# A change to a kernel

A Trainium2 kernel in Tile. Each change is traced through the code before it is run; then its result is given, and at the end why.

## The inputs

From the reference program:

~~~python
D_MODEL = 1024
BATCH = 1
SEQ = 256
DEPTH = 1
HEAD_DIM = D_MODEL // 16
GLA_HEADS = 4
GLA_DK = HEAD_DIM // 2
GLA_DV = HEAD_DIM
GLA_GATE_RANK = 16
GLA_GATE_TAU = 16.0
GLA_CHUNK = 64
CONV_CH = 4 * HEAD_DIM
CONV_GROUPS = 4
CONV_WIDTH = 31
DIFF_HEADS = 4
DIFF_D = HEAD_DIM
Q_BLOCK = 128
D_MIX = GLA_HEADS * GLA_DV + CONV_CH + DIFF_HEADS * 2 * DIFF_D
IN_SPLITS = (GLA_HEADS * GLA_DK, GLA_HEADS * GLA_DK, GLA_HEADS * GLA_DV, GLA_GATE_RANK,
             GLA_HEADS * GLA_DV, 2 * CONV_CH, DIFF_HEADS * 2 * DIFF_D,
             DIFF_HEADS * 2 * DIFF_D, DIFF_HEADS * 2 * DIFF_D)
N_IN = sum(IN_SPLITS)
N_GROUPS = 4
EXPERTS_PER_GROUP = 4
N_EXPERTS = N_GROUPS * EXPERTS_PER_GROUP
TOP_K = 2
D_EXPERT = D_MODEL // 4
EPS = 1e-6
DEPTH_2 = 2
HEAD_DIM_2 = D_MODEL // 16
NSA_HEADS = 8
NSA_KV_GROUPS = 2
FOX_HEADS = 4
MOBA_HEADS = 4
MIX_WIDTH = (NSA_HEADS + FOX_HEADS + MOBA_HEADS) * HEAD_DIM_2
ROPE_DIM = HEAD_DIM_2 // 4
ROPE_THETA = 500000.0
CMP_LEN = 32
def setup_inputs(seed=0):
    out = dict(first_inputs(seed))
    for name, value in second_inputs(seed + 1).items():
        if name != "x":
            out[name + "_2"] = value
    return out
def setup_inputs(seed=0):
    import zlib
    import numpy as np
    out = dict(_drawn_inputs(seed))
    spreads = {}
    factors = {'gla_norm_g': 5.258,
     'conv_norm_g': 5.446,
     'conv_norm_b': 8.0,
     'diff_qnorm_g': 2.752,
     'diff_knorm_g': 2.942,
     'diff_lq2': 8.0,
     'diff_subln_g': 2.906,
     'router_group_b': 6.696,
     'router_expert_b': 7.85,
     'norm_g_2': 3.64,
     'b_ada_2': 6.119,
     'fox_fbias_2': 64.0,
     'cmp_pos_2': 7.072}
    for name, (base, spread) in spreads.items():
        noise = np.random.default_rng([zlib.crc32(name.encode()), seed]).standard_normal(out[name].shape)
        drawn = base * np.exp(spread * noise) if base else spread * noise
        out[name] = __import__('jax').numpy.asarray(drawn.astype(out[name].dtype))
    for name, factor in factors.items():
        out[name] = (out[name] * factor).astype(out[name].dtype)
    return out
~~~

## The kernel

This version passes the check below. Parts that the changes do not touch are left out, as marked.

~~~python
import math
from contextlib import ExitStack
import numpy as np
import concourse.bacc as bacc
import concourse.bass as bass
import concourse.tile as tile
from concourse import mybir
F32 = mybir.dt.float32
F32R = mybir.dt.float32r
BF = mybir.dt.bfloat16
I32 = mybir.dt.int32
U8 = mybir.dt.uint8
AF = mybir.ActivationFunctionType
OP = mybir.AluOpType
AX = mybir.AxisListType
PSUM = bass.MemoryType.PSUM
P = 128
S = 256
D = 1024
NC = 8
ADW = 512
HOLD = (1, 6)
FOX = 1
ADA1 = (10, 6)
ADA = ((1, 10, 0, 1, 6, 4, 12, 3), (2, 6, 7, 2, 8, 4, 8, 0))
DSPLIT = 512
RINGS = (4, 5)
DFF = 2816
NFF = DFF // P
EPS = 1e-6
NEG = -1e30
LAM_INIT = 0.8 - 0.6 * math.exp(0.0)
def _t_pieces(w, cols):
    w = w[:, cols]
    n = w.shape[1] // 256
    return np.ascontiguousarray(w.reshape(NC, P, n, 2, P).transpose(2, 1, 0, 3, 4)).reshape(n, P, 2048)
def _n_pieces(w, cols, per):
    w = w[:, cols]
    n = w.shape[1]
    return np.ascontiguousarray(w.reshape(NC // per, per, P, n).transpose(0, 2, 1, 3)).reshape(NC // per, P, per * n)
def _pc(v):
    v = np.asarray(v).reshape(-1, P)
    return v.T
def _rep(v, n):
    return np.tile(np.asarray(v).reshape(-1), n).reshape(-1, P).T
def _pad128(v):
    v = np.asarray(v).reshape(-1)
    o = np.zeros((P, 1), v.dtype)
    o[: v.size, 0] = v
    return o
VEC = {}
def _vec_layout():
    off = 0
    for name, n in (
        ("mix_g", 8), ("ffn_g", 8), ("norm2", 48), ("final_g", 8), ("b_ada", 144), ("c", 8),
        ("conv_w", 62), ("conv_b", 2), ("conv_g", 2), ("conv_nb", 2), ("qg", 1), ("kg", 1),
        ("subln", 4), ("gla_g", 2), ("lam", 4), ("foxb", 8), ("pos", 64), ("rbr", 20),
    ):
        VEC[name] = (off, n)
        off += n
    return off
NVEC = _vec_layout()
def _constants():
    k = {}
    i = np.arange(P)
    f = np.float32
    k["blk"] = (i[:, None] // 64 == i[None, :] // 64).astype(f)
    k["ident"] = np.eye(P, dtype=f)
    k["mask"] = np.where(i[None, :] > i[:, None], NEG, 0.0).astype(f)
    sets = np.zeros((9, P, P), f)
    tt = i[:, None]
    ii = i[None, :]
    sets[0] = (tt > ii)
    for n in range(7):
        s = 64 >> n
        mid = ii // (2 * s) * 2 * s + s
        sets[1 + n] = np.where(ii >= mid, (tt >= mid) & (tt <= ii), (tt > ii) & (tt < mid))
    sets[8] = (tt <= ii)
    k["gsets"] = np.ascontiguousarray(sets.transpose(1, 0, 2)).reshape(P, 9 * P) * f(1 / 16)
    m = np.zeros((7, P, P), bool)
    jj, iq = i[:, None], i[None, :]
    for n in range(7):
        s = 64 >> n
        m[n] = (jj // (2 * s) == iq // (2 * s)) & (jj % (2 * s) < s) & (iq % (2 * s) >= s)
    k["gmask"] = np.ascontiguousarray(m.transpose(1, 0, 2)).reshape(P, 7 * P).astype(f)
    k["tri"] = np.concatenate([-(jj <= iq).astype(f), -np.ones((P, P), f)], axis=1)
    sel = np.zeros((P, 4, P), f)
    for h in range(4):
        sel[h:96:32, h] = 1
    k["sel"] = sel.reshape(P, 4 * P)
    ch, col = i // 16, i % 16
    t = np.arange(S)
    cm = np.where((col[None, :] < 15) & (16 * col[None, :] + 31 <= t[:, None]), 0.0, NEG).astype(f)[:, :16]
    k["cmask"] = np.ascontiguousarray(cm.reshape(2, P, 16).transpose(1, 0, 2)).reshape(P, 32)
    comb = np.zeros((P, 32), f)
    for j in range(4):
        for w in range(32):
            if w % 16 < 15:
                comb[32 * j + w, w] = 1
                comb[32 * j + 15, w] = 1
    k["comb"] = comb
    vb = np.zeros((P, 4, 2), f)
    for p in range(P):
        vb[p, p // 32, (p % 32) // 16] = 1
    k["vbm"] = vb.reshape(P, 8)
    k["iota"] = np.tile(np.arange(128, dtype=f) - 4095, (P, 1))
    k["base"] = np.tile(np.concatenate([np.arange(4, dtype=f), np.arange(4, dtype=f) - 1]), (P, 1))
    k["idx"] = np.tile(np.array([4.0, 3.0, 2.0, 1.0], f), (P, 2))
    inv = np.array([1065353216, 1044812719, 1025116360, 1005516622, 985226530, 965724408, 945754308, 925697959],
                   np.uint32).view(f)
    k["inv"] = np.tile(inv, (P, 2))
    k["blob"] = np.concatenate([k.pop(n) for n in BLOB], axis=1)
    return k
BLOB = {}
NBLOB = 0
for _n, _w in (("ident", 128), ("blk", 128), ("tri", 256), ("idx", 8), ("base", 8), ("inv", 16)):
    BLOB[_n] = (NBLOB, _w)
    NBLOB += _w
_IN_OFF = np.cumsum([0, 128, 128, 256, 16, 256, 512, 512, 512, 512])
_IN2 = {}
_o = 0
for _n, _w in (("q", 512), ("kc", 128), ("vc", 128), ("ks", 128), ("vs", 128), ("kw", 128), ("vw", 128), ("gate", 24),
               ("fq", 256), ("fk", 256), ("fv", 256), ("ff", 4), ("mq", 256), ("mk", 256), ("mv", 256)):
    _IN2[_n] = np.arange(_o, _o + _w)
    _o += _w
_QPERM = np.concatenate([np.arange(64) + 64 * (g * 4 + r) for r in range(4) for g in range(2)])
def prepare(inp):
    a = {k: np.asarray(v) for k, v in inp.items()}
    o = {}
    o["xT"] = np.ascontiguousarray(a["x"][0].T.reshape(NC, P, S).transpose(1, 0, 2)).reshape(P, NC * S)
    gq, gk, gv, glr, og, cu, dq, dk, dv = [np.arange(_IN_OFF[i], _IN_OFF[i + 1]) for i in range(9)]
    w = a["w_in"][0]
    o["w1t"] = _t_pieces(w, np.concatenate([cu, gq, gk, og]))
    o["w1n"] = np.concatenate([_n_pieces(w, c, 4) for c in (dq, dk, dv)])
    o["w1gv"] = _n_pieces(w, np.concatenate([gv, glr]), 4)
    wo = a["w_out"][0]
    o["w1o"] = _t_pieces(np.concatenate([wo[:256], wo[512:], wo[256:512]], axis=0), np.arange(D))
    o["gw"] = np.concatenate([a["gla_gate_w"][0], a["gla_gate_b"]], axis=0)
    rw = np.concatenate([a["router_group_w"][0], a["router_expert_w"][0]], axis=1)
    o["rw"] = np.ascontiguousarray(rw.reshape(NC, P, 20).transpose(1, 0, 2)).reshape(P, 160)
    gu = np.concatenate([a["expert_w_gate"][0], a["expert_w_up"][0]], axis=2)
    o["egu"] = np.ascontiguousarray(gu.reshape(16, 2, 4, P, 512).transpose(0, 1, 3, 2, 4)).reshape(32, P, 2048)
    o["edn"] = np.ascontiguousarray(a["expert_w_down"][0].reshape(16, 2, P, D).transpose(0, 2, 1, 3)).reshape(16, P, 2048)
    o["grep"] = np.ascontiguousarray(np.tile(a["ffn_norm_g"], (P, 1)))
    f32 = np.float32
    lam = np.concatenate([_pad128(a[n]) for n in ("diff_lq1", "diff_lk1", "diff_lq2", "diff_lk2")], axis=1)
    rb = np.tile(np.concatenate([a["router_group_b"][0], a["router_expert_b"][0]])[None], (P, 1))
    cp = a["cmp_pos_2"].reshape(2, 2, 16, 2, 64).transpose(3, 4, 0, 1, 2).reshape(P, 64)
    cw = a["conv_w"][0].reshape(31, 2, P).transpose(2, 1, 0).reshape(P, 62)
    vec = [
        _pc(a["mix_norm_g"]), _pc(a["ffn_norm_g"]), _pc(a["norm_g_2"]), _pc(a["final_g_2"]), _pc(a["b_ada_2"]),
        _pc(a["c_2"]), cw, _pc(a["conv_b"]), _pc(a["conv_norm_g"]), _pc(a["conv_norm_b"]),
        _rep(a["diff_qnorm_g"], 2), _rep(a["diff_knorm_g"], 2), np.tile(a["diff_subln_g"][0][:, None], (1, 4)),
        _rep(a["gla_norm_g"], 4), lam, np.tile(a["fox_fbias_2"].reshape(1, 8), (P, 1)), cp, rb,
    ]
    o["vec"] = np.ascontiguousarray(np.concatenate(vec, axis=1))
    assert o["vec"].shape == (P, NVEC) and o["vec"].dtype == f32
    o["posi"] = np.ascontiguousarray(a["positions_2"].reshape(2, P).T)
    c2 = _IN2
    n2 = [c2["q"][_QPERM], np.concatenate([c2["kc"], c2["ks"], c2["kw"]]), np.concatenate([c2["mq"], c2["mk"]]),
          np.concatenate([c2["vc"], c2["vs"], c2["vw"], c2["gate"], c2["ff"]]), np.concatenate([c2["fv"], c2["mv"]])]
    for l in range(2):
        w = a["w_in_2"][l]
        for i, c in enumerate(n2):
            o[f"w2n{i}_{l}"] = _n_pieces(w, c, 4)
        o[f"w2t_{l}"] = _t_pieces(w, np.concatenate([c2["fq"], c2["fk"]]))
        o[f"cw1_{l}"] = np.ascontiguousarray(
            a["cmp_w1_2"][l].reshape(2, 2, 8, P, 256).transpose(0, 1, 3, 2, 4)).reshape(4, P, 2048)
        o[f"cw2_{l}"] = np.ascontiguousarray(
            a["cmp_w2_2"][l].reshape(2, 2, P, 64).transpose(2, 0, 1, 3)).reshape(P, 256)
        wo = a["w_out_2"][l]
        o[f"w2o_{l}"] = _t_pieces(np.concatenate([wo[:512][_QPERM], wo[512:]], axis=0), np.arange(D))
        wa = a["w_ada_2"][l].reshape(NC, P, 18, 512)
        o[f"wada_{l}"] = np.ascontiguousarray(
            wa[:, :, :16].reshape(NC, P, 4, 2048).transpose(2, 0, 1, 3)).reshape(32, P, 2048)
        o[f"wadb_{l}"] = np.ascontiguousarray(
            wa[:, :, 16:].reshape(4, 2, P, 1024).transpose(0, 2, 1, 3)).reshape(4, P, 2048)
        for f in range(2):
            w13 = a["ffn_w13_2"][l, f].reshape(NC, P, 2, NFF, P).transpose(3, 1, 0, 2, 4)
            o[f"w13_{l}{f}"] = np.ascontiguousarray(w13).reshape(NFF, P, 2048)
            w2 = a["ffn_w2_2"][l, f].reshape(2, 11, P, NC, P).transpose(3, 0, 2, 1, 4)
            o[f"w2_{l}{f}"] = np.ascontiguousarray(w2).reshape(16, P, 1408)
    for n, v in _constants().items():
        o["k_" + n] = v
    return o
class Net:
    def __init__(self, nc, tc, ap, out, es):
        self.nc, self.tc, self.ap, self.out = nc, tc, ap, out
        self.n = 0
        self.es = es
        pool = lambda name, bufs, **k: es.enter_context(tc.tile_pool(name=name, bufs=bufs, **k))
        self.ps_pool = pool("ps", 2, space=PSUM)
        self.kp = pool("const", 1)
        self.w_es = es.enter_context(ExitStack())
        self.rings(4, 4)
        self.hl_p = pool("hl", 1)
        self.x_p = pool("x", 1)
        self.wk = pool("wk", 5)
        self.sm = pool("sm", 3)
        self.m1_es = ExitStack()
        self.m1_p = self.m1_es.enter_context(tc.tile_pool(name="m1const", bufs=1))
        self.es = es
        self.ar_es = ExitStack()
        self.tab = None
        self.nsplit = 1000
        self.loaded = []
        self.ada_at = 0
        self.ada_acc = self.ada_sum = None
        self.tog = 0
        self.cyc = 0
    def rings(self, raw, split):
        self.w_es.close()
        pool = lambda name, bufs: self.w_es.enter_context(self.tc.tile_pool(name=self.nm(name), bufs=bufs, side="right"))
        self.raw_p, self.hi_p, self.lo_p = pool("raw", raw), pool("hi", split), pool("lo", split)
    def nm(self, s):
        self.n += 1
        return f"{s}_{self.n}"
    def t(self, pool, shape, dt=F32, tag="t", bufs=None):
        k = {} if bufs is None else {"bufs": bufs}
        return pool.tile(shape, dt, tag=tag, name=self.nm(tag), **k)
    def ps(self, ring="a"):
        if ring == "x":
            ring = "ddeeaa"[self.cyc % 6]
            self.cyc += 1
        return self.t(self.ps_pool, [P, 512], F32, "ps" + ring, bufs=1 if ring in "nm" else 2)
    def phase(self, name):
        es = ExitStack()
        mp = es.enter_context(self.tc.tile_pool(name=name, bufs=1))
        return es, lambda shape, tag, bufs=1, dt=F32: self.t(mp, shape, dt, tag, bufs)
    def w256(self):
        return self.t(self.wk, [P, 256], F32, "w256")
    def w512(self):
        return self.t(self.wk, [P, 512], F32, "w512", bufs=4)
    def small(self, n, tag=None):
        tag = tag or f"s{n}"
        return self.t(self.sm, [P, n], F32, tag)
    def raw(self):
        return self.t(self.raw_p, [P, NC * 258], F32, "raw")
    def piece(self, dram, nk, wid, raw=None):
        nc = self.nc
        if raw is None and self.loaded:
            raw, step = self.loaded.pop(0)
            return self.split(raw, nk, wid, step)
        if raw is None:
            raw = self.raw()
        nc.sync.dma_start(raw[:, :nk * wid], dram)
        return self.split(raw, nk, wid)
    def split(self, raw, nk, wid, step=1024):
# ... lines 249 to 252 left out
        for k0 in range(0, nk, per):
            k1 = min(nk, k0 + per)
            F = (k1 - k0) * wid
# ... lines 256 to 261 left out
            self.nsplit += 1
            for f in range(0, F, DSPLIT):
                g = min(F, f + DSPLIT)
                ins = nc.vector.tensor_tensor(lo[:, f:g], src[:, f:g], hi[:, f:g].bitcast(F32), OP.subtract)
                if HOLD[0] < self.nsplit <= HOLD[1]:
# ... lines 267 to 298 left out
    def pair(self, dram, hl, ring="d", one=False):
        pss = [self.ps(ring), self.ps(ring)]
        self.mm_t(pss, self.piece(dram, NC, 256), 256, P, hl, 0, True, True, one)
        return pss
    def halfB(self, ps, M=P, scale=1.0):
        tb = self.w256()
        self.nc.scalar.activation(tb[:M], ps[:M, 256:512], AF.Copy, scale=scale)
        return tb
    def put_hl(self, hl, c, h32, shift=None):
        nc = self.nc
        if shift is None:
            nc.scalar.activation(hl[:, c, 0, :], h32, AF.Copy)
            nc.vector.tensor_tensor(hl[:, c, 1, :], h32, hl[:, c, 0, :].bitcast(F32), OP.subtract)
        else:
            nc.scalar.activation(hl[:, c, 0, :], h32, AF.Identity, bias=shift)
            nc.vector.scalar_tensor_tensor(hl[:, c, 1, :], h32, shift, hl[:, c, 0, :].bitcast(F32), OP.add, OP.subtract)
    def hl(self):
        return self.t(self.hl_p, [P, NC, 2, 256], F32R, "hl")
    def cp(self, out, in_):
        self.tog ^= 1
        if self.tog:
            self.nc.scalar.activation(out, in_, AF.Copy)
        else:
            self.nc.vector.tensor_copy(out, in_)
    def setup(self):
        nc = self.nc
        self.XT = self.x_p.tile([P, NC, S], F32, name="XT")
        xs = self.ap["xT"].rearrange("p (c s) -> p c s", c=NC)
        raw = self.raw()
# ... lines 328 to 333 left out
        self.vec = self.kp.tile([P, NVEC], F32, name="vec")
        nc.scalar.dma_start(self.vec, self.ap["vec"])
        self.eps = self.kp.tile([P, 1], F32, name="eps")
        nc.vector.memset(self.eps, EPS)
        nc.vector.memset(self.const("ones", [P, P], F32), 1.0)
    def setup_consts(self):
        nc = self.nc
        blob = self.kp.tile([P, NBLOB], F32, name="blob")
# ... lines 342 to 344 left out
        self.k["gsets"] = self.m1_p.tile([P, 9 * P], F32, name="k_gsets")
# ... lines 346 to 362 left out
    def const(self, name, shape, dt):
        self.k[name] = (self.m1_p if name[:2] == "gm" else self.kp).tile(shape, dt, name="k_" + name)
        return self.k[name]
    def mark(self, s):
        pass
    def v(self, name, i=0, n=1):
        o = VEC[name][0]
        return self.vec[:, o + i:o + i + n]
# ... lines 371 to 388 left out
    def sum_sq(self, m):
        nc = self.nc
        if m == 0:
            self.nps = self.ps("n")
        sq = self.w512()
        nc.scalar.activation(sq, self.XT[:, m:m + 2, :].rearrange("p a b -> p (a b)"), AF.Square)
        for e in range(2):
            nc.tensor.matmul(self.nps[:, :256], self.k["ones"], sq[:, 256 * e:256 * e + 256], start=(m + e == 0),
                             stop=(m + e == NC - 1))
    def rstd(self, ps, scale, out=None):
        nc = self.nc
        r = self.w256()
        self.act(r, ps, AF.Ln, bias=self.eps, scale=scale)
        q = self.w256() if out is None else out
        self.act(q, r, AF.Exp, scale=-0.5)
        return q
    def act(self, *a, **k):
        ins = self.nc.scalar.activation(*a, **k)
        if self.tab is not None and self.tab[0] is self.nc.cur_bb:
            self.after(ins, self.tab[1])
            self.tab[2].append(ins)
    def after(self, ins, prev):
        self.tc.add_manual_dep(ins.ins, prev.ins.name, mybir.DependencyInfo(
            mybir.DependencyClass.NoSync, mybir.DependencyReason.DATA), reason="activation table")
    def halves(self, product, prev=None):
        return self.together(2, lambda h: product(1 - h), prev)
    def together(self, n, product, prev=None):
        for i in range(n):
            with ExitStack() as es:
                if i:
                    es.enter_context(self.tc.high_priority())
                ins = product(i)
            if prev is not None:
                self.after(ins, prev)
            prev = ins
        return prev
    def table(self, name):
        ins = self.tc.keep_in_program_order(self.nc.scalar.preload_act_table_set(name))
        if self.tab is not None and self.tab[0] is self.nc.cur_bb:
            for p in [self.tab[1]] + self.tab[2]:
                self.after(ins, p)
        self.tab = (self.nc.cur_bb, ins, [])
    def norm(self, gs, shift=None):
        r = self.rstd(self.nps[:, :256], 1.0 / D)
        hl = self.hl()
        self.normalize(hl, r, gs, shift)
        return hl
    def normalize(self, hl, r, gs, shift=None):
        nc = self.nc
        for c in range(NC):
            h = self.w256()
            nc.vector.scalar_tensor_tensor(h, self.XT[:, c, :], gs[:, c:c + 1], r, OP.mult, OP.mult)
            self.put_hl(hl, c, h, None if shift is None else shift[:, c:c + 1])
# ... lines 442 to 463 left out
    def newton(self, x, n):
        nc = self.nc
        y = self.small(n, f"ny{n}")
        t = self.small(n, f"nt{n}")
        nc.vector.tensor_scalar(y.bitcast(I32), x.bitcast(I32), -0.5, 1597463007.0, OP.mult, OP.add)
        for _ in range(4):
            nc.vector.tensor_tensor(t, y, y, OP.mult)
            nc.vector.scalar_tensor_tensor(t, t, -0.5, x, OP.mult, OP.mult)
            nc.vector.scalar_tensor_tensor(y, t, 1.5, y, OP.add, OP.mult)
        return y
    def log_sigmoid(self, out, L, n, T):
        nc = self.nc
        m = self.w256()[:, :n]
        nc.vector.scalar_tensor_tensor(m, L, -1.0, L, OP.mult, OP.min)
        self.act(m, m, AF.Exp)
        self.act(m, m, AF.Ln, bias=1.0)
        nc.vector.scalar_tensor_tensor(out, L, 0.0, m, OP.min, OP.subtract)
    def resid(self, ps, m, gate=None, one=False):
        nc = self.nc
        x = self.XT[:, m, :]
        g = 1.0 if gate is None else gate[:, m:m + 1]
        if not one:
            tb = self.halfB(ps, scale=g)
        nc.vector.scalar_tensor_tensor(x, ps[:, 0:256], g, x, OP.mult, OP.add)
        if not one:
            nc.vector.tensor_tensor(x, x, tb, OP.add)
    def out_proj(self, dram, hl, gate=None, after=None, early=None):
        for j in range(4):
            one = j == 3
            for a, ps in enumerate(self.pair(dram[j], hl, "x", one)):
                m = 2 * j + a
                self.resid(ps, m, gate, one)
                after(m) if after else self.add_sq(m, 2)
                if early:
                    early(m)
# ... lines 499 to 513 left out
    def ff_early(self, dram, raw=None):
# ... lines 515 to 534 left out
    def ff_joined(self, hT, pss, r):
        nc = self.nc
        u, v, b = self.w256(), self.w256(), self.small(2, "ffb")
        for a, (t, ps) in enumerate(zip((u, v), pss)):
            nc.vector.tensor_copy(b[:, a:a + 1], ps[:, 256:257])
            nc.vector.tensor_tensor(t, ps[:, 0:256], r, OP.mult)
        self.act(u, u, AF.Silu, bias=b[:, 0:1])
        nc.vector.scalar_tensor_tensor(v, v, b[:, 1:2], u, OP.add, OP.mult)
        self.put_hl(hT, 0, v)
    def ff_out(self, hT, dram, gate, after, gs=None):
# ... lines 545 to 561 left out
        hl = self.hl()
# ... lines 563 to 588 left out
        def end():
            es2.close()
            es.close()
            self.ada_pool(2)
            self.second_consts()
        self.moe_end = end
    def second_consts(self):
        m2 = self.es.enter_context(self.tc.tile_pool(name="m2const", bufs=1))
        tmp = self.w512()
        self.nc.sync.dma_start(tmp, self.ap["k_sel"])
        self.k["selb"] = m2.tile([P, 512], BF, name="k_selb")
        self.nc.vector.tensor_copy(self.k["selb"], tmp)
        for n in ("cmask", "comb", "vbm"):
            self.k[n] = m2.tile(list(self.ap["k_" + n].shape), F32, name="k_" + n)
            self.nc.sync.dma_start(self.k[n], self.ap["k_" + n])
# ... lines 604 to 611 left out
        ps = self.ps("n")
# ... lines 613 to 627 left out
        def evac(u, ps, sc=1.0):
            tb = self.halfB(ps, scale=sc)
            nc.vector.scalar_tensor_tensor(u, ps[:, 0:256], sc, tb, OP.mult, OP.add)
            nc.vector.tensor_tensor(u, u, r, OP.mult)
        def scaled(out, ps, t):
            self.tog ^= 1
            if self.tog:
                nc.scalar.activation(out, ps, AF.Copy, scale=rn[:, t:t + 1])
            else:
                nc.vector.tensor_scalar(out, ps, rn[:, t:t + 1], None, OP.mult)
        av = []
        for a, ps in enumerate(first):
# ... lines 640 to 642 left out
        for a, ps in enumerate(self.pair(self.ap["w1t"][1], hl)):
# ... lines 644 to 648 left out
        for a, ps in enumerate(self.pair(self.ap["w1t"][3], hl)):
# ... lines 650 to 671 left out
        for a, ps in enumerate(self.pair(self.ap["w1t"][2], hl)):
# ... lines 673 to 691 left out
        def normed(y, sq, kind, sc):
            pm = self.ps("a")
            nc.tensor.matmul(pm, self.k[kind], sq, start=True, stop=True)
            r = self.w512()
            self.act(r, pm, AF.Ln, bias=self.eps, scale=sc)
            self.act(r, r, AF.Exp, scale=-0.5)
            y = y.rearrange("p a b -> p (a b)")
            nc.vector.tensor_tensor(y, y, r, OP.mult)
        def put2(c, y):
            nc.scalar.activation(mix[:, c:c + 2, 0, :], y, AF.Copy)
            nc.vector.tensor_tensor(mix[:, c:c + 2, 1, :], y, mix[:, c:c + 2, 0, :].bitcast(F32), OP.subtract)
# ... lines 703 to 733 left out
    def gla(self, T, lr, gw, qk, gv, sog):
# ... lines 735 to 739 left out
        L = self.w256()
# ... lines 741 to 743 left out
        EX = T([P, 8, 256], "gEX")
# ... lines 745 to 759 left out
        SA, SX = T([P, 8, P], "gSA"), T([P, 4, P], "gSX")
# ... lines 761 to 879 left out
    def mask_pair(self, p0, p1):
        nc, mb = self.nc, self.k["maskb"]
        nc.tensor.matmul(p0[:, 0:256], self.k["identb"], mb[:, 0:256], start=False, stop=True, skip_group_check=True)
        nc.tensor.matmul(p1.rearrange("p (e k) -> p e k", e=2)[:, :, P:256], self.k["identb"],
                         mb[:, 0:256].rearrange("p (e k) -> p e k", e=2), start=False, stop=True, skip_group_check=True)
    def neg_max(self, p0, p1):
        nc = self.nc
        n0, n1 = self.small(2, "n0"), self.small(2, "n1")
        nc.vector.tensor_reduce(n0, p0[:, 0:256].rearrange("p (e k) -> p e k", e=2), AX.X, OP.max, negate=True)
        nc.vector.tensor_reduce(n1, p1.rearrange("p (e k) -> p e k", e=2), AX.X, OP.max, negate=True)
        return n0, n1
    def prob_t(self, w0, w1):
        nc = self.nc
        pt = self.ps("e")
        nc.tensor.transpose(pt[:, 0:P], w0, self.k["ident"])
        nc.tensor.transpose(pt[:, P:256], w1[:, 0:P], self.k["ident"])
        nc.tensor.transpose(pt[:, 256:384], w1[:, P:256], self.k["ident"])
        aT = self.w512()
        self.cp(aT[:, 0:384], pt[:, 0:384])
        return aT
    def rope_tables(self):
        nc = self.nc
        pi = self.kp.tile([P, 2], I32, name="posi")
        nc.scalar.dma_start(pi, self.ap["posi"])
        pf = self.kp.tile([P, 2], F32, name="posf")
        nc.vector.tensor_copy(pf, pi)
        self.cos = self.kp.tile([P, 2, 16], F32, name="cosr")
        self.sin = self.kp.tile([P, 2, 16], F32, name="sinr")
# ... lines 908 to 934 left out
    def ada_setup(self):
        nc = self.nc
        ca = self.kp.tile([P, 8], F32, name="cact")
        self.act(ca, self.v("c", 0, 8), AF.Silu)
        self.cact = self.kp.tile([P, 8, 32], F32, name="cact32")
        nc.vector.tensor_copy(self.cact, ca[:, :, None].to_broadcast([P, 8, 32]))
        self.mod = [self.kp.tile([P, 72], F32, name=f"mod{l}") for l in range(2)]
        self.gs = [self.kp.tile([P, 24], F32, name=f"gs{l}") for l in range(2)]
    def ada_pool(self, bufs=0):
        self.ar_es.close()
        if bufs:
            self.ar_p = self.ar_es.enter_context(self.tc.tile_pool(name=self.nm("adaraw"), bufs=bufs, side="right"))
    def ada(self, n, acc=None):
        for _ in range(n):
            if self.ada_at < 80:
                self.ada_step(self.ada_at // 40, self.ada_at % 40 // 8, self.ada_at % 8, acc)
                self.ada_at += 1
    def ada_mm(self, lhsT, rhs, nj, stop):
        if self.ada_acc is None:
            self.ada_acc, start = self.ps("m"), True
        else:
            start = False
        n = 128 * nj
        self.together(4, lambda j: self.nc.tensor.matmul(
            self.ada_acc[32 * j:32 * j + 32, :n], lhsT, rhs[:, n * j:n * j + n], start=start, stop=stop,
            tile_position=(0, 32 * j)))
    def ada_flush(self, stop=False):
        if self.ada_sum is not None:
            acc, nj = self.ada_sum
            self.ada_mm(self.k["ones"][:, 0:32], acc, nj, stop)
            self.ada_sum = None
# ... lines 966 to 974 left out
        raw = self.ada_raw[:, o:o + 512 * nj]
# ... lines 976 to 1015 left out
        hl = self.norm(*sub(1))
# ... lines 1017 to 1028 left out
    def ffn_phase(self, l, f, n):
        es, T = self.phase(f"ffn{l}{f}")
        hT = T([P, NFF, 2, 256], "hT", 1, F32R)
        return es, hT, T([P, 2048], "acc") if n and self.ada_at < 80 else None
# ... lines 1033 to 1041 left out
        hl = self.xg[:, :, :, 0:256] if len(self.xg.shape) == 4 else self.hl()
# ... lines 1043 to 1054 left out
    def rope(self, Q, nh, t):
        nc = self.nc
        t1 = self.t(self.wk, [P, 8, 16], F32, "rp1", bufs=2)
        t2 = self.t(self.wk, [P, 8, 16], F32, "rp2", bufs=2)
        cs = self.cos[:, t, None, :].to_broadcast([P, nh, 16])
        nc.vector.tensor_tensor(t1[:, :nh], Q[:, :, 0:16], cs, OP.mult)
        for a in range(2):
            sn = self.sin[:, t, None, 8 * a:8 * a + 8].to_broadcast([P, nh, 8])
            nc.vector.tensor_tensor(t2[:, :nh, 8 * a:8 * a + 8], Q[:, :, 8 - 8 * a:16 - 8 * a], sn, OP.mult)
        nc.vector.tensor_tensor(Q[:, :, 0:16], t1[:, :nh], t2[:, :nh], OP.add)
    def nat(self, dram, n, hl):
        pq = [self.ps("d"), self.ps("d")]
        for j in range(2):
            self.mm_n(pq, self.piece(dram[j], 4, n), n, hl, 4 * j, j == 0, j == 1)
        return pq
    def heads_t(self, src, dst, ring):
        nc = self.nc
        for rp in range(2):
            pt = self.ps(ring)
            for r in range(2):
                for t in range(2):
                    o = (2 * rp + r) * P
                    nc.tensor.transpose(pt[:, r * 256 + t * P:r * 256 + t * P + P], src[:, t, o:o + P], self.k["ident"])
            self.cp(dst[:, 2 * rp:2 * rp + 2, :].rearrange("p a b -> p (a b)"), pt)
# ... lines 1079 to 1122 left out
        def fox_qk(j):
            for a, ps in enumerate(self.pair(ap[f"w2t_{l}"][j], hl)):
                sc = 0.125 if j == 0 else 1.0
                tb = self.halfB(ps, scale=sc)
                nc.vector.scalar_tensor_tensor(fT[:, j, a, :], ps[:, 0:256], sc, tb, OP.mult, OP.add)
# ... lines 1128 to 1182 left out
    def compressed(self, l, T, kn, vn, qT, sg, po):
# ... lines 1184 to 1215 left out
        H = self.w512()
# ... lines 1217 to 1236 left out
        KB = T([P, 2, 2, 16], "KB", 1, F32R)
# ... lines 1238 to 1248 left out
        VB = self.w512().rearrange("p (h d) -> p h d", h=8)
# ... lines 1250 to 1257 left out
        SC = T([P, 2, 8, 16], "SC")
# ... lines 1259 to 1345 left out
        sel = self.k["selb"].rearrange("p (h q) -> p h q", h=4)
        pw = {}
        su = T([P, 4, 2], "su2", 2)
        w0s = T([P, 2, 2, P], "aP0", 3)
        pms, pr = [[self.ps(ring), self.ps(ring)] for ring in "ae"], None
        for e in range(2):
            for i, (q, n) in enumerate(((0, P), (P, 256))):
                pr = self.halves(lambda hb: nc.tensor.matmul(
                    pms[hb][i][:, e * n:e * n + n], qT[64 * hb:64 * hb + 64, e, q:q + P], kT[64 * hb:64 * hb + 64, ko + e, 0:n],
                    start=(e == 0), stop=False, skip_group_check=True), pr)
        for hb in range(2):
            p0, p1 = pms[hb]
            if NB is not None:
                for e in range(2):
                    for p, n in ((p0, P), (p1, 256)):
                        nc.tensor.matmul(p[:, e * n:e * n + n], sel[0:96, 2 * e + hb, :], NB[0:96, 0:n], start=False, stop=False,
                                         skip_group_check=True)
            self.mask_pair(p0, p1)
            n0, n1 = self.neg_max(p0, p1)
            w1s = T([P, 2, 256], "aP1", 6)
            for e in range(2):
                h = 2 * e + hb
                w0, w1 = w0s[:, hb, e], w1s[:, e]
                self.act(w0, p0[:, e * P:e * P + P], AF.Exp, bias=n0[:, e:e + 1], accum_out=su[:, h, 0:1])
                self.act(w1, p1[:, e * 256:e * 256 + 256], AF.Exp, bias=n1[:, e:e + 1], accum_out=su[:, h, 1:2])
                pw[h] = (w0, w1)
        suf = su.rearrange("p a b -> p (a b)")
        nc.vector.reciprocal(suf, suf)
        for e in range(2):
            po = self.ps("n")
            pTs = []
            for hb in range(2):
                h = 2 * e + hb
                w0, w1 = pw[h]
                nc.vector.tensor_scalar(w0, w0, su[:, h, 0:1], None, OP.mult)
                nc.vector.tensor_scalar(w1, w1, su[:, h, 1:2], None, OP.mult)
                pTs.append(self.prob_t(w0, w1))
            for t in range(2):
                self.halves(lambda hb: nc.tensor.matmul(
                    po[64 * hb:64 * hb + 64, t * P:256], v[:, t, vo + 64 * (2 * e + hb):vo + 64 * (2 * e + hb) + 64],
                    pTs[hb][:, 256 * t:256 + P * t], start=(t == 0), stop=(t == 1), tile_position=(0, 64 * hb)))
            self.put_hl(mix, c0 + e, po[:, 0:256])
    def final(self):
        nc = self.nc
        r = self.rstd(self.nps[:, :256], 1.0 / D)
        g = self.v("final_g", 0, 8)
        for c in range(NC):
            nc.scalar.activation(self.XT[:, c, :], self.XT[:, c, :], AF.Copy, scale=g[:, c:c + 1])
        ov = self.out.rearrange("p (c s) -> p c s", c=NC)
        c = 0
        for n in (1, 1, 2, 2, 2):
            x = self.XT[:, c:c + n]
            nc.vector.tensor_tensor(x, x, r[:, None, :].to_broadcast([P, n, 256]), OP.mult)
            nc.sync.dma_start(ov[:, c:c + n], x)
            c += n
    def run(self):
        self.setup()
        self.first_block()
        for l in range(2):
            self.layer(l)
        self.ada_pool()
        self.final()
class Moe:
    def __init__(self, net, T):
        self.net, self.T, self.T0 = net, T, T
        nc = net.nc
        self.grep = T([P, 2 * D], "m8", 4)[:, :D]
        nc.sync.dma_start(self.grep, net.ap["grep"])
        self.hh, self.hw = T([P, 2, D], "m8", 4, F32R), T([P, 2, D], "m8", 4, F32R)
        self.iota = T([P, 128], "iota")
        nc.sync.dma_start(self.iota, net.ap["k_iota"][:, 0:128])
        self.ssp = T([P, 2, 4], "ssp")
        self.psr = net.ps("n")
        rw = T([P, NC, 20], "rw")
        nc.sync.dma_start(rw.rearrange("p a b -> p (a b)"), net.ap["rw"])
        nc.vector.tensor_tensor(rw, rw, net.v("ffn_g", 0, 8)[:, :, None].to_broadcast([P, NC, 20]), OP.mult)
        self.rw = rw
        self.pt = None
        self.loaded = {}
    def token_rows(self, m):
        net, nc = self.net, self.net.nc
        if m % 2 == 0:
            self.pt = net.ps("e")
        for t in range(2):
            x = net.XT[:, m, t * P:(t + 1) * P]
            nc.tensor.matmul(self.psr[:, 20 * t:20 * t + 20], x, self.rw[:, m, :], start=(m == 0 and t == 0),
                             stop=(m == NC - 1), skip_group_check=True)
            o = t * 256 + (m % 2) * P
            nc.tensor.transpose(self.pt[:, o:o + P], x, net.k["ident"])
        if m % 2:
            j = m // 2
            sl = slice(j * 256, j * 256 + 256)
            pt = self.pt.rearrange("p (t d) -> p t d", t=2)
            for t in range(2):
                nc.scalar.activation(net.w256(), pt[:, t], AF.Square, accum_out=self.ssp[:, t, j:j + 1])
            h = net.w512().rearrange("p (t d) -> p t d", t=2)
            nc.vector.tensor_tensor(h, pt, self.grep[:, None, sl].to_broadcast([P, 2, 256]), OP.mult)
            nc.scalar.activation(self.hh[:, :, sl], h, AF.Copy)
            nc.vector.tensor_tensor(self.hw[:, :, sl], h, self.hh[:, :, sl].bitcast(F32), OP.subtract)
    def route(self):
        net, nc, T = self.net, self.net.nc, self.T0
        V = nc.vector
        s = lambda *n, dt=F32: T([P, 2, *n], net.nm("r"), 1, dt)
        B = lambda a, n=4: a.to_broadcast([P, 2, n])
        idx = net.k["idx"].rearrange("p (t e) -> p t e", t=2)
        ss = T([P, 2], "rss")
        V.tensor_reduce(ss, self.ssp, AX.X, OP.add)
        net.act(ss, ss, AF.Ln, bias=net.eps, scale=1.0 / D)
        self.ep = s(5)
        self.rs = self.ep[:, :, 4]
        net.act(self.rs, ss, AF.Exp, scale=-0.5)
        lg = s(20)
        for t in range(2):
            V.scalar_tensor_tensor(lg[:, t], self.psr[:, 20 * t:20 * t + 20], self.rs[:, t:t + 1],
                                   net.v("rbr", 0, 20), OP.mult, OP.add)
        gl, el = lg[:, :, 0:4], lg[:, :, 4:20].rearrange("p t (g e) -> p t g e", g=4)
        def first_max(src, m=None):
            if m is None:
                m = s(1)
                V.tensor_reduce(m, src, AX.X, OP.max)
            oh, k = s(4), s(1)
            V.tensor_tensor(oh, src, B(m), OP.is_equal)
            V.tensor_tensor(oh, oh, idx, OP.mult)
            V.tensor_reduce(k, oh, AX.X, OP.max)
            V.tensor_tensor(oh, idx, B(k), OP.is_equal)
            return m, oh, k
        gm, goh, gk = first_max(gl)
        gob = s(4, dt=BF)
        V.tensor_copy(gob, goh)
        ones = net.k["onesb"]
        pk = net.ps("n")
        for t in range(2):
            nc.tensor.matmul(pk[:, 60:64], ones, gob[:, t, :], start=(t == 0), stop=(t == 1))
        ix, gi = idx[:, 0], self.net.k["base"]
        cm, b, sm = T([P, 1], "cm"), T([P, 1], "cb"), T([P, 1], "csm")
        oh = T([P, 4], "coh")
        V.tensor_reduce(cm, pk[:, 60:64], AX.X, OP.max)
        V.scalar_tensor_tensor(oh, pk[:, 60:64], cm, ix, OP.is_equal, OP.mult)
        V.tensor_reduce(sm, oh, AX.X, OP.max)
        V.tensor_scalar(b, sm, -1.0, 4.0, OP.mult, OP.add)
        qf = T([P, 4], "qf")
        V.scalar_tensor_tensor(qf, gi[:, 4:8], b, gi[:, 4:8], OP.is_ge, OP.add)
        V.tensor_copy(qf[:, 0:1], b)
        order = T([P, 4], "order", 1, I32)
        V.tensor_copy(order, qf)
        self.experts = T([P, 16], "experts", 1, I32)
        load = lambda i: nc.values_load(order[0:1, i:i + 1], engines=(mybir.EngineType.SP,), min_val=0, max_val=3)
        self.order = [load(0)]
        self.order += [load(i) for i in range(1, 4)]
        for j in range(2):
            net.loaded.append((self.raw(0, 0, j), 1024))
        self.loaded = {k: self.raw(*k) for k in ((1, 0, 0), (1, 1, 0), (1, 0, 1), (1, 1, 1))}
        seg, se = s(4, 4), s(4)
        V.tensor_tensor(seg, el, goh[:, :, :, None].to_broadcast([P, 2, 4, 4]), OP.mult)
        V.tensor_reduce(se, seg.rearrange("p t g e -> p t e g"), AX.X, OP.add)
        em, o1, _ = first_max(se)
        d = s(2, 4)
        V.tensor_tensor(d[:, :, 0], se, B(em), OP.subtract)
        V.tensor_tensor(d[:, :, 1], gl, B(gm), OP.subtract)
        net.act(d, d, AF.Exp)
        ep = d[:, :, 0]
        e2 = s(4)
        V.scalar_tensor_tensor(e2, o1, -4.0, ep, OP.mult, OP.add)
        _, o2, _ = first_max(e2)
        V.tensor_tensor(o1, o1, o2, OP.add)
        cho = s(4, 4, dt=BF)
        V.tensor_tensor(cho, goh[:, :, :, None].to_broadcast([P, 2, 4, 4]), o1[:, :, None, :].to_broadcast([P, 2, 4, 4]), OP.mult)
        tri = net.k["trib"]
        c0, c1 = (cho[:, t].rearrange("p g e -> p (g e)") for t in range(2))
        nc.tensor.matmul(pk[:, 0:16], tri[:, 0:P], c0, start=True, stop=True)
        nc.tensor.matmul(pk[:, 16:32], tri[:, P:256], c0, start=True, stop=False)
        nc.tensor.matmul(pk[:, 16:32], tri[:, 0:P], c1, start=False, stop=True)
        nc.tensor.matmul(pk[:, 32:48], ones, c0, start=True, stop=False)
        nc.tensor.matmul(pk[:, 32:48], ones, c1, start=False, stop=True)
        kf, rk, big = T([P, 4], "kf"), s(4), T([P, 4], "big")
        V.tensor_scalar(kf, qf, -1.0, 4.0, OP.mult, OP.add)
        V.tensor_tensor(rk, kf[:, None, :].to_broadcast([P, 2, 4]), B(gk), OP.is_equal)
        V.tensor_scalar(big, gi[:, 0:4], b, 64.0, OP.is_equal, OP.mult)
        pl, place = s(4, 4), s(4)
        V.tensor_tensor(pl, pk[:, 0:32].rearrange("p (t g e) -> p t g e", t=2, g=4), cho, OP.mult)
        V.tensor_reduce(place, pl.rearrange("p t g e -> p t e g"), AX.X, OP.add)
        sl = s(4)
        V.scalar_tensor_tensor(sl, o1, -4096.0, place, OP.mult, OP.subtract)
        self.slot = s(4, 4)
        V.tensor_tensor(self.slot, rk[:, :, :, None].to_broadcast([P, 2, 4, 4]), sl[:, :, None, :].to_broadcast([P, 2, 4, 4]), OP.mult)
        V.scalar_tensor_tensor(self.experts.rearrange("p (r e) -> p r e", r=4), qf[:, :, None].to_broadcast([P, 4, 4]), 4.0,
                               gi[:, None, 0:4].to_broadcast([P, 4, 4]), OP.mult, OP.add)
        ov = T([P, 4, 4], "ov")
        V.tensor_tensor(ov, pk[:, 32:48].rearrange("p (g e) -> p g e", g=4), big[:, :, None].to_broadcast([P, 4, 4]), OP.subtract)
        V.tensor_reduce(sm, ov, AX.XY, OP.max)
        self.more = T([P, 1], "more", 1, I32)
        V.tensor_scalar(self.more, sm, 64.5, None, OP.is_gt)
        V.tensor_tensor(ep, ep, o1, OP.mult)
        qs = s(2)
        V.tensor_reduce(qs, d, AX.X, OP.add)
        f = s(1)
        V.tensor_tensor(f, qs[:, :, 0:1], qs[:, :, 1:2], OP.mult)
        V.reciprocal(f, f)
        V.tensor_tensor(self.ep[:, :, 0:4], ep, B(f), OP.mult)
    TILES = [(0, (e,)) for e in range(4)] + [(r, (2 * q, 2 * q + 1)) for r in range(1, 4) for q in range(2)]
    WORK = (0, 4, 1, 5, 2, 6, 3, 7, 8, 9)
    def weights(self, r, e, j):
        if j == 2:
            return self.net.ap["edn"][bass.ds(self.order[r] * 4 + e, 1)].rearrange("a p n -> (a p) n")
        return self.net.ap["egu"][bass.ds(self.order[r] * 8 + (2 * e + j), 1)].rearrange("a p n -> (a p) n")
    def raw(self, r, e, j):
        if (r, e, j) in self.loaded:
            return self.loaded.pop((r, e, j))
        raw = self.net.raw()[:, 0:2048]
        self.net.nc.sync.dma_start(raw, self.weights(r, e, j))
        return raw
    def slots(self, t, r, e, n, slot, out):
        self.net.nc.vector.tensor_scalar(out, self.iota[:, :n], slot[:, t, r, e:e + 1], None, OP.is_equal)
    def slot_gates(self, lhsT, tiles):
        net, nc = self.net, self.net.nc
        n = len(tiles)
        ps = net.ps("n")
        ep = self.T([P, 2, 2, 5], "ep2", 1, F32R)
        nc.vector.tensor_copy(ep[:, :, 0], self.ep)
        nc.vector.tensor_tensor(ep[:, :, 1], self.ep, ep[:, :, 0].bitcast(F32), OP.subtract)
        for g in range(n):
            for t in range(2):
                nc.tensor.matmul(ps[:, 10 * g:10 * g + 10], lhsT(t, g), ep[:, t].rearrange("p a c -> p (a c)"), start=(t == 0),
                                 stop=(t == 1))
        gs = self.T([P, n, 2], f"gs{n}")
        lo = self.T([P, n, 5], "gslo")
        pv = ps[:, 0:10 * n].rearrange("p (n a c) -> p n a c", a=2, c=5)
        nc.vector.tensor_copy(lo, pv[:, :, 1])
        nc.vector.tensor_tensor(lo, lo, pv[:, :, 0], OP.add)
        pv = lo
        nc.vector.tensor_copy(gs[:, :, 1], pv[:, :, 4])
        for g, (r, es) in enumerate(tiles):
            for h, e in enumerate(es):
                p = slice(64 * h, 64 * h + P // len(es))
                nc.vector.tensor_tensor(gs[p, g, 0:1], pv[p, g, e:e + 1], gs[p, g, 1:2], OP.mult)
        return gs
    def split_in(self, e, xh, xl):
        net, nc = self.net, self.net.nc
        pg = net.ps("d")
        for j in range(2):
            for hi, lo, ks in net.piece(self.weights(0, e, j), 4, 512):
                for i, k in enumerate(ks):
                    c = 4 * j + k
                    wh, wl = hi[:, 512 * i:512 * i + 512], lo[:, 512 * i:512 * i + 512]
                    nc.tensor.matmul(pg, xh(c), wh, start=(c == 0), stop=False)
                    nc.tensor.matmul(pg, xh(c), wl, start=False, stop=False)
                    nc.tensor.matmul(pg, xl(c), wh, start=False, stop=(c == NC - 1))
        return pg
    def hidden(self, pg, gs):
        net, nc = self.net, self.net.nc
        s, hd = net.w256(), net.w256()
        net.act(s, pg[:, 0:256], AF.Silu, scale=gs[:, 1:2])
        nc.vector.scalar_tensor_tensor(hd, s, gs[:, 0:1], pg[:, 256:512], OP.mult, OP.mult)
        pt = net.ps("m")
        for k in range(2):
            nc.tensor.transpose(pt[:, k * P:(k + 1) * P], hd[:, k * P:(k + 1) * P], net.k["ident"])
        return pt
    def split_out(self, e, pg, gs):
        net, nc = self.net, self.net.nc
        pt = self.hidden(pg, gs)
        hT = self.T([P, 2, 256], "ehT", 2, F32R)
        nc.scalar.activation(hT[:, 0, :], pt[:, 0:256], AF.Copy)
        nc.vector.tensor_tensor(hT[:, 1, :], pt[:, 0:256], hT[:, 0, :].bitcast(F32), OP.subtract)
        y = [net.ps("e"), net.ps("e")]
        for hi, lo, ks in net.piece(self.weights(0, e, 2), 2, 1024):
            k = ks[0]
            th, tl = hT[:, 0, k * P:(k + 1) * P], hT[:, 1, k * P:(k + 1) * P]
            for b in range(2):
                wh, wl = hi[:, 512 * b:512 * b + 512], lo[:, 512 * b:512 * b + 512]
                nc.tensor.matmul(y[b], th, wh, start=(k == 0), stop=False)
                nc.tensor.matmul(y[b], th, wl, start=False, stop=False)
                nc.tensor.matmul(y[b], tl, wh, start=False, stop=(k == 1))
        return y
    def whole(self, out, lhsT, rhs, es, start, stop):
        nc = self.net.nc
        if len(es) == 1:
            nc.tensor.matmul(out, lhsT, rhs(0), start=start, stop=stop)
            return
        p = lambda h: slice(64 * h, 64 * h + 64)
        self.net.halves(lambda h: nc.tensor.matmul(out[p(h)], lhsT[:, p(h)], rhs(h), start=start, stop=stop,
                                                   tile_position=(0, 64 * h)))
    def whole_in(self, r, es, x, raws=None):
        pg = self.net.ps("d")
        for j in range(2):
            raw = [self.raw(r, e, j) if raws is None else raws(h, r, e, j) for h, e in enumerate(es)]
            for k in range(4):
                c = 4 * j + k
                self.whole(pg, x(c), lambda h: raw[h][:, 512 * k:512 * k + 512], es, c == 0, c == NC - 1)
        return pg
    def whole_out(self, r, es, pg, gs, raws=None):
        net, nc = self.net, self.net.nc
        pt = self.hidden(pg, gs)
        hT = self.T([P, 256], "ehf", 2)
        nc.scalar.activation(hT, pt[:, 0:256], AF.Copy)
        y = [net.ps("e"), net.ps("e")]
        raw = [self.raw(r, e, 2) if raws is None else raws(h, r, e, 2) for h, e in enumerate(es)]
        for k in range(2):
            for b in range(2):
                o = 1024 * k + 512 * b
                self.whole(y[b], hT[:, k * P:(k + 1) * P], lambda h: raw[h][:, o:o + 512], es, k == 0, k == 1)
        return y
    def rows_out(self, y, yo):
        nc = self.net.nc
        for b in range(2):
            yv = y[b].rearrange("p (a s) -> p a s", a=2)
            hi, lo = yo[:, 0, 2 * b:2 * b + 2], yo[:, 1, 2 * b:2 * b + 2]
            nc.scalar.activation(hi, yv, AF.Copy)
            nc.vector.tensor_tensor(lo, yv, hi.bitcast(F32), OP.subtract)
        return yo
    def tokens(self, pm, ring="m"):
        net, nc = self.net, self.net.nc
        pt = net.ps(ring)
        for t in range(2):
            nc.tensor.transpose(pt[:, t * P:t * P + P], pm(t).bitcast(F32), net.k["ident"])
        PT = self.T([P, 256], "PT", 2, F32R)
        nc.scalar.activation(PT, pt[:, 0:256], AF.Copy)
        return PT
    def scatter(self, y, PT, rings, after=None):
        net, nc = self.net, self.net.nc
        pss = [net.ps(r) for r in rings]
        n = len(rings)
        for m0 in range(0, 4, n):
            if m0:
                pss = [net.ps(r) for r in rings]
            for k, ps in enumerate(pss):
                for e in range(2):
                    for i in range(2):
                        nc.tensor.matmul(ps[:, 256 * e:256 * e + 256], y[:, i, m0 + k, e * P:(e + 1) * P], PT,
                                         start=(e == 0 and i == 0), stop=(i == 1), skip_group_check=True)
            for k, ps in enumerate(pss):
                m = 2 * (m0 + k)
                x = net.XT[:, m:m + 2, :].rearrange("p a b -> p (a b)")
                nc.vector.tensor_tensor(x, ps, x, OP.add)
                if after:
                    after(m)
    def run(self):
        net, nc, T = self.net, self.net.nc, self.T
        net.mark("route")
        self.route()
        hh, hw = self.hh, self.hw
        Pm = self.T0([P, 2, 1280], "Pm", 1, F32R)
        for t in range(2):
            for e in range(4):
                self.slots(t, 0, e, P, self.slot, Pm[:, t, e * P:(e + 1) * P])
        net.mark("ovf")
        more = nc.values_load(self.more[0:1, 0:1], min_val=0, max_val=1)
        with net.tc.If(more > 0, preferred_fallthrough_block=True):
            self.further()
        net.tc.no_sync_barrier()
        net.mark("gather")
        xs = (net.t(net.hl_p, [P, NC, 512], F32R, "hl"), T([P, NC, 514], "xl", 1, F32R))
        for c in range(NC):
            for src, dst in zip((hh, hw), xs):
                pg = net.ps("x")
                for t in range(2):
                    nc.tensor.matmul(pg, src[:, t, c * P:(c + 1) * P], Pm[:, t, 0:512], start=(t == 0), stop=(t == 1))
                if c % 2 or dst is xs[0]:
                    nc.scalar.activation(dst[:, c, 0:512], pg, AF.Copy)
                else:
                    nc.vector.tensor_copy(dst[:, c, 0:512], pg)
        for t in range(2):
            nc.vector.tensor_tensor(Pm[:, t, 512:].rearrange("p (c n) -> p c n", n=64),
                                    self.iota[:, None, :64].to_broadcast([P, 12, 64]),
                                    self.slot[:, t, 1:4].rearrange("p r e -> p (r e)")[:, :, None].to_broadcast([P, 12, 64]),
                                    OP.is_equal)
        gs = self.slot_gates(lambda t, g: Pm[:, t, g * P:(g + 1) * P], self.TILES)
        net.table("silu_and_others")
        def gathered(r):
            x = net.t(net.hl_p, [P, NC, 512], F32, "hl")[:, :, 0:256] if r == 3 else T([P, NC, 256], "xp")
            o = 256 * (r + 1)
            for c in range(NC):
                pg = net.ps("x")
                for i, src in enumerate((hh, hw)):
                    for t in range(2):
                        nc.tensor.matmul(pg[:, :256], src[:, t, c * P:(c + 1) * P], Pm[:, t, o:o + 256],
                                         start=(i == t == 0), stop=(i == t == 1))
                net.cp(x[:, c, :], pg[:, :256])
            return x
        net.mark("moe")
        last = None
        def after(m):
            nonlocal last
            if m == 0:
                last = T([P, NC * 514], "xl")
                net.raw0 = last[:, NC * 258:]
            net.sum_sq(m)
            for e in range(2):
                net.early(net.gs[0][:, 0:8], net.mod[0][:, 0:8], m + e, last)
        n = len(self.WORK)
        x, yos = {}, [self.T0([P, 2, 4, 256], "m8", 4, F32R) for _ in range(2)]
        pgs, ys = {}, {}
        for i in range(n + 2):
            if i < n:
                g = self.WORK[i]
                r, es = self.TILES[g]
                if r and r not in x:
                    x[r] = gathered(r)
                if r == 0:
                    sl = slice(g * P, (g + 1) * P)
                    pgs[g] = self.split_in(g, lambda c: xs[0][:, c, sl], lambda c: xs[1][:, c, sl])
                else:
                    o = (g % 2) * P
                    pgs[g] = self.whole_in(r, es, lambda c: x[r][:, c, o:o + P])
            if i >= 2:
                g = self.WORK[i - 2]
                PT = self.tokens(lambda t: Pm[:, t, g * P:(g + 1) * P])
                if i == n + 1:
# ... lines 1753 to 1755 left out
            if 1 <= i <= n:
                g = self.WORK[i - 1]
                r, es = self.TILES[g]
                y = self.whole_out(r, es, pgs.pop(g), gs[:, g]) if r else self.split_out(g, pgs.pop(g), gs[:, g])
                ys[g] = self.rows_out(y, yos[i % 2])
    def further(self):
        net, nc, T = self.net, self.net.nc, self.T
        raw = net.t(net.hl_p, [P, 2, 2048], F32, "hl")
        slot = T([P, 2, 16], "s2")
# ... lines 1765 to 1770 left out
        with net.tc.For_i(0, 16) as i:
# ... lines 1772 to 1784 left out
            PT = self.tokens(lambda t: Pm[:, t])
# ... lines 1786 to 1793 left out
            def raws(h, r, e, j):
                src = self.net.ap["edn"][bass.ds(w, 1)] if j == 2 else self.net.ap["egu"][bass.ds(w * 2 + j, 1)]
                nc.sync.dma_start(raw[:, j % 2], src.rearrange("a p n -> (a p) n"))
                return raw[:, j % 2]
# ... lines 1798 to 1800 left out
def build(nc, tc, ap, out):
    with ExitStack() as es:
        n = Net(nc, tc, ap, out, es)
        n.run()
def kernel(**inputs):
    from concourse.bass_utils import run_bass_kernel_spmd
    arrays = prepare(inputs)
    nc = bacc.Bacc("TRN2", target_bir_lowering=False, num_devices=1)
    ap = {n: nc.dram_tensor(n, a.shape, mybir.dt.from_np(a.dtype), kind="ExternalInput").ap() for n, a in arrays.items()}
    out = nc.dram_tensor("yT", (P, NC * S), F32, kind="ExternalOutput").ap()
    with tile.TileContext(nc) as tc:
        build(nc, tc, ap, out)
    r = run_bass_kernel_spmd(nc, [arrays], core_ids=[0])
    y = r.results[0]["yT"].reshape(P, NC, S).transpose(2, 1, 0).reshape(1, S, D)
    return np.ascontiguousarray(y)
~~~

## The check

Each version is built for the chip and then run in the instruction-level simulator with its race detector on. The run must end, and the outputs must be finite and agree with the reference within bounds. A version can fail by a data race, a semaphore race, a deadlock, NaN or inf, wrong values, a read of memory that it has not written, or a refusal by the build. The simulator fills memory that was never written with NaN and refuses most reads of bytes that still belong to an earlier tile. Tile gives a tile its slot at its first write; tiles of one tag take their slots in the order in which the code first writes them, while other ready work may be reordered; a deadlock over slots is found when the kernel is built.

## Change 1, to the kernel above

~~~diff
--- before.py
+++ after.py
@@ -1543,7 +1543,7 @@
         V.reciprocal(f, f)
         V.tensor_tensor(self.ep[:, :, 0:4], ep, B(f), OP.mult)
     TILES = [(0, (e,)) for e in range(4)] + [(r, (2 * q, 2 * q + 1)) for r in range(1, 4) for q in range(2)]
-    WORK = (0, 4, 1, 5, 2, 6, 3, 7, 8, 9)
+    WORK = (0, 4, 5, 1, 6, 7, 2, 8, 9, 3)
     def weights(self, r, e, j):
         if j == 2:
             return self.net.ap["edn"][bass.ds(self.order[r] * 4 + e, 1)].rearrange("a p n -> (a p) n")
~~~

### Trace

1. The one hunk reorders `WORK` from (0,4,1,5,2,6,3,7,8,9) to (0,4,5,1,6,7,2,8,9,3). This moves the trip on which each `TILES` entry but 0 and 4 runs `split_in`/`whole_in`, `tokens` and `*_out`. It touches `gathered(r)` and its tiles (tag "xp" in `T`, tag "hl" in `hl_p`), `xs[0]`, `xs[1]` (tag "xl"), `self.loaded`, `net.loaded`, the raw ring, `yos`, and PSUM rings "d", "x", "e", "m".

2. Tiles: `TILES[0..3]` = (0,(e,)); 4,5 have r=1; 6,7 have r=2; 8,9 have r=3. New trips:
- i=0: g0 `split_in`
- i=1: g4, `gathered(1)`
- i=2: g5
- i=3: g1 `split_in`
- i=4: g6, `gathered(2)`
- i=5: g7
- i=6: g2 `split_in`
- i=7: g8, `gathered(3)`
- i=8: g9
- i=9: g3 `split_in`

The old order ran g3 on i=6 and `gathered(3)` on i=8. All ten indices still occur once, and `gs[:, g]`, the `Pm` columns `g * P` and `o = (g % 2) * P` go by g, not by the trip.

3. Preloaded pieces. `net.loaded` holds `self.raw(0, 0, j)` for j=0,1, popped by the first two `piece` calls. g0 is still first, so they meet the right expert. `self.loaded` holds (1,0,0), (1,1,0), (1,0,1), (1,1,1), popped by key in `raw`; g4 has es=(0,1) and still runs on i=1. The prefetch and the order agree.

4. Tag "xp": `T([P, NC, 256], "xp")` with `bufs=1` serves x[1] and x[2]. x[1] is read by g4 (i=1) and g5 (i=2); x[2] is first written on i=4. Every reader of x[1] is traced before that write, and x[2] is read on i=4 and i=5. The single slot passes on cleanly.

5. Tag "hl": the pool is `self.hl_p = pool("hl", 1)`, one slot. `xs[0]` is `net.t(net.hl_p, [P, NC, 512], F32R, "hl")`. `gathered` takes `x = net.t(net.hl_p, [P, NC, 512], F32, "hl")[:, :, 0:256] if r == 3`, same pool and tag. Is `xs[0]` dead when x[3] is first written? Its readers are the matmuls `nc.tensor.matmul(pg, xh(c), wh, ...)` in `split_in`, with `xh = lambda c: xs[0][:, c, sl]`, for g=0..3. In the old order the last one, g3, came on i=6, two trips before `gathered(3)`. In the new order `gathered(3)` is on i=7 and g3 on i=9, so x[3]'s first write, `net.cp(x[:, c, :], pg[:, :256])` at c=0, needs a slot that is released only after g3's `split_in`.

6. Can g3's `split_in` run ahead of that copy, since ready work may be reordered? Its accumulator is `pg = net.ps("d")`, and `ps` gives `bufs=1 if ring in "nm" else 2`, so tag "psd" has two slots. Trace order on "psd" from i=7: the `gathered(3)` tiles that `"ddeeaa"[self.cyc % 6]` puts on "d", then g8's `pg`, g9's `pg`, g3's `pg`. Eight consecutive `cyc` values cover all six positions, so at least two `gathered(3)` tiles are "d" tiles. Their only reader is the `net.cp` into x[3], which waits for the "hl" slot. They take both "psd" slots and hold them.

7. The cycle. Tiles of one tag are first written in trace order, so g3's `pg` comes after those two tiles and needs one of their slots. g3's matmuls wait for a "psd" slot; the slot waits for the copy into x[3]; the copy waits for the "hl" slot; the "hl" slot waits for g3's matmuls to read `xs[0]`. A second loop exists beside it: g8's `pg` is first written by `self.whole(pg, x(c), ...)`, which reads x[3], and it must precede g3's `pg` in the tag's order. No schedule breaks either loop.

8. Remaining places. Tag "xl": `last = T([P, NC * 514], "xl")` reuses the slot of `xs[1]` in `after(0)`. The printed branch `if i == n + 1:` is trip 11, after g3's read on i=9; lines 1753 to 1755, which would pass `after`, are left out and are not guessed at. `yos[i % 2]` alternates by trip as before. `pgs` holds at most two live "d" tiles per trip, unchanged by the order. `split`, which holds the hi/lo ring use, is partly left out; the finding does not rest on it. No tile, shape or operand is new, so space stays as it was.

9. Weighing. The slot cycle of steps 5 to 7 follows from printed lines and holds on every schedule. Because x[3] cannot get the slot while `xs[0]` has a reader outstanding, no stale read or wrong value is reached, and nothing runs. The forecast is a deadlock over the "hl" and "psd" slots, found when the kernel is built.

Verdict before the run: it deadlocks (chance of passing: 3 in 100).

### Result

The version deadlocked.

~~~text
DeadlockException: Deadlock detected!
Tile xl_700_3223 (needed by I-3267, InstDMACopy from kernel.py::529) is waiting for a slot of tag 'xl' of pool 'moe1' (bufs=1); all of that tag's slots are held by xl_430_2017.
Tile hl_602_2798 (needed by I-2816, InstTensorCopy from kernel.py::322) is waiting for a slot of tag 'hl' of pool 'hl' (bufs=1); all of that tag's slots are held by hl_429_2016.
Tile psa_609_2835 (needed by I-2836, InstMatmult from kernel.py::1720) is waiting for a slot of tag 'psa' of pool 'ps' (bufs=2); all of that tag's slots are held by psa_603_2799, psa_604_2805.
Tile pse_626_2911 (needed by I-2925, InstMatmult from kernel.py::1615) is waiting for a slot of tag 'pse' of pool 'ps' (bufs=2); all of that tag's slots are held by pse_607_2823, pse_608_2829.
Tile raw_636_2954 (needed by I-2955, InstDMACopy from kernel.py::1555) is waiting for a slot of tag 'raw' of pool 'raw_326' (bufs=6); all of that tag's slots are held by raw_612_2848, raw_613_2850, raw_614_2860, raw_615_2862, raw_634_2942, raw_635_2944.
If the tiles on a line above must be live at the same time, raise bufs= for their tag or give some of them another tag.
  line 1811, in kernel: with tile.TileContext(nc) as tc:
~~~

## Trying a fix

Step 5 found it: `hl_602_2798`, x[3] at one of its copies (I-2816), waits for the one "hl" slot held by `hl_429_2016`, `xs[0]`, which g3 still has to read. x[3] needs a slot already free on trip 7; "xp" is, since x[2] ends with g7.

~~~diff
--- before.py
+++ after.py
@@ -1712,5 +1712,5 @@
         net.table("silu_and_others")
         def gathered(r):
-            x = net.t(net.hl_p, [P, NC, 512], F32, "hl")[:, :, 0:256] if r == 3 else T([P, NC, 256], "xp")
+            x = T([P, NC, 256], "xp")
             o = 256 * (r + 1)
             for c in range(NC):
~~~

x[3] now waits only for g6 and g7, traced on trips 4 and 5, while `xs[0]` keeps "hl" until g3 on trip 9. The "xp" tile already has this shape and dtype, so space does not grow. "xl" stays held until g3, but `last` is written on trip 11. The remaining risk is a second cycle over the raw or PSUM rings, or in lines 1753 to 1755; every printed release there precedes its reuse in trace order. Chance of passing: 90 in 100.

The patched version passed the check.

The pass confirms that moving x[3] to "xp" ends the deadlock; the patched version was not run on a chip. The patch cures the fault and keeps the new `WORK`. It gives up any overlap of x[3]'s copies with g7's reads of x[2]. Putting 3 before 8 in `WORK` is another place to mend, untested alone. That `last` is written on trip 11 is likely, since it rests on lines 1753 to 1755.

## Why change 1 failed

A `bufs=1` slot passes on only after its holder's last use, and tiles of one tag are first written in code order. In the kernel above g3 read `xs[0]` on trip 6, before `gathered(3)` on trip 8, and that order alone made the shared "hl" slot safe.

On a chip. The build stops while the instructions are being ordered, so no program exists and nothing reaches a chip.

The trace in hindsight. Steps 5 and 7 decided it and hold; step 7's second loop, in which g8's `pg` reads x[3] and precedes g3's, closes the cycle. The message confirms the "hl" wait but lists no "psd" wait, so the psd hold of steps 6, 7 and 9 follows from the code only. The raw ring, named in step 1, was never traced, yet it is likely a further loop: g3's weights queue behind those of g8 and g9, and its `bufs=6` comes from the message, not from a printed line. Step 8's "xl" check stopped at left-out lines; that tag's wait is likely only downstream of g3. The patched version shows that giving x[3] another slot is enough, with the new order kept and no second fault behind the first.

To carry over. When a work list is reordered, find each tag that has more tiles than slots and check that the last use of the tile that gives up a slot is still traced before the first write of the tile that takes it. If it is not, check whether that last use needs, directly or through other work, a slot or a result that waits for the later tile; if it does, and no other slot of the tag can come free, no schedule exists.
